# A change to a kernel

A Trainium2 kernel in Tile for eight cores. Each change is traced through the code before it is run; then its result is given, and at the end why.

## The inputs

From the reference program:

~~~python
D_MODEL = 2048
BATCH = 1
SEQ = 256
DEPTH = 1
CHUNK = 64
Q_BLOCK = 128
MIX_WIDTH = D_MODEL
EPS = 1e-6
MLA_HEADS = 8
MLA_Q_LORA = 512
MLA_KV_LORA = 256
MLA_NOPE = 128
MLA_ROPE = 64
MLA_V = 128
ROPE_BASE = 10000.0
SB_HEADS = 8
SB_DIM = 64
FOX_HEADS = 8
FOX_DIM = 64
IN_SIZES = (MLA_Q_LORA, MLA_KV_LORA, MLA_ROPE, 3 * SB_HEADS * SB_DIM, 3 * FOX_HEADS * FOX_DIM, FOX_HEADS)
IN_WIDTH = MLA_Q_LORA + MLA_KV_LORA + MLA_ROPE + 3 * SB_HEADS * SB_DIM + 3 * FOX_HEADS * FOX_DIM + FOX_HEADS
OUT_SIZES = (MLA_HEADS * MLA_V, SB_HEADS * SB_DIM, FOX_HEADS * FOX_DIM)
D_FF = 4 * D_MODEL
kernel_name = 'hybrid_mla_stickbreak_fox_block'
_drawn_inputs = setup_float32
def setup_float32(seed: int = 0) -> dict:
    key = jax.random.key(0)
    ks = jax.random.split(key, 20)
    n = jax.random.normal
    f32 = jnp.float32
    L, D = DEPTH, D_MODEL
    return {
        'x': n(ks[0], (BATCH, SEQ, D), f32),
        'c': n(ks[1], (BATCH, D), f32),
        'w_ada': n(ks[2], (L, D, 6 * D), f32) * (0.5 * D ** -0.5),
        'b_ada': n(ks[3], (L, 6 * D), f32) * 0.01,
        'norm_mix': 1.0 + 0.02 * n(ks[4], (L, D), f32),
        'w_in': n(ks[5], (L, D, IN_WIDTH), f32) * D ** -0.5,
        'q_norm': 1.0 + 0.02 * n(ks[6], (L, MLA_Q_LORA), f32),
        'w_uq': n(ks[7], (L, MLA_Q_LORA, MLA_HEADS * (MLA_NOPE + MLA_ROPE)), f32) * MLA_Q_LORA ** -0.5,
        'kv_norm': 1.0 + 0.02 * n(ks[8], (L, MLA_KV_LORA), f32),
        'w_ukv': n(ks[9], (L, MLA_KV_LORA, MLA_HEADS * (MLA_NOPE + MLA_V)), f32) * MLA_KV_LORA ** -0.5,
        'b_forget': 0.1 * n(ks[10], (L, FOX_HEADS), f32),
        'out_norm': 1.0 + 0.02 * n(ks[11], (L, MIX_WIDTH), f32),
        'w_out': n(ks[12], (L, MIX_WIDTH, D), f32) * MIX_WIDTH ** -0.5,
        'norm_ffn': 1.0 + 0.02 * n(ks[13], (L, D), f32),
        'w_ff1': n(ks[14], (L, D, D_FF), f32) * D ** -0.5,
        'w_ff2': n(ks[15], (L, D_FF, D), f32) * D_FF ** -0.5,
        'final_norm': 1.0 + 0.02 * n(ks[16], (D,), f32),
    }
def setup_float32(seed=0):
    import zlib
    import numpy as np
    out = dict(_drawn_inputs(seed))
    spreads = {}
    factors = {'b_ada': 2.997,
     'norm_mix': 8.0,
     'q_norm': 8.0,
     'kv_norm': 8.0,
     'b_forget': 8.0,
     'out_norm': 21.845,
     'norm_ffn': 16.76,
     'final_norm': 24.563}
    for name, (base, spread) in spreads.items():
        noise = np.random.default_rng([zlib.crc32(name.encode()), seed]).standard_normal(out[name].shape)
        drawn = base * np.exp(spread * noise) if base else spread * noise
        out[name] = __import__('jax').numpy.asarray(drawn.astype(out[name].dtype))
    for name, factor in factors.items():
        out[name] = (out[name] * factor).astype(out[name].dtype)
    return out
def setup_inputs():
    return {k: jnp.asarray(v).astype(jnp.bfloat16) for k, v in setup_float32(0).items()}
~~~

## The kernel

This version passes the check below.

~~~python
from contextlib import ExitStack
import numpy as np
import concourse.bass as bass
import concourse.tile as tile
from concourse import mybir
CORES = ("core_a", "core_b", "hbm")
BF = mybir.dt.bfloat16
F16 = mybir.dt.float16
F32 = mybir.dt.float32
ACT = mybir.ActivationFunctionType
OP = mybir.AluOpType
AX = mybir.AxisListType
ET = mybir.EngineType
EPS = 1e-6
NEG = -1e30
def input_shard_spec():
    return {
        "w_uq": (None, None, CORES),
        "w_ukv": (None, None, CORES),
        "w_out": (None, None, CORES),
        "norm_mix": (None, CORES),
        "norm_ffn": (None, CORES),
        "w_ff1": (None, None, CORES),
        "w_ff2": (None, CORES, None),
        "final_norm": (CORES,),
        "b_forget": (None, CORES),
    }
def rope_table():
    pos = np.arange(256, dtype=np.float32)
    inv = np.float32(10000.0) ** (-np.arange(0, 64, 2, dtype=np.float32) / np.float32(64))
    ang = pos[:, None] * inv[None, :].astype(np.float32)
    c, s = np.cos(ang).T, np.sin(ang).T
    return np.concatenate([c, c, s, s], axis=0).astype(np.float16)
def gate_rows():
    m = np.zeros((8, 128), np.float16)
    m[np.arange(8), 120 + np.arange(8)] = 1.0
    return m
def kernel(tc: tile.TileContext, ins: dict, outs: list) -> None:
    nc = tc.nc
    out = outs[0]
    V, S, G, T = nc.vector, nc.scalar, nc.gpsimd, nc.tensor
    table = nc.inline_tensor(rope_table())
    gates = nc.inline_tensor(gate_rows())
    def mm(o, lhsT, rhs, start, stop):
        return T.matmul(o, lhsT, rhs, start=start, stop=stop, skip_group_check=True)
    with ExitStack() as late:
        late.enter_context(tc.manual_schedule(engines={ET.SP, ET.PE, ET.Activation, ET.DVE, ET.Pool}))
        sp = late.enter_context(tc.sbuf_pool(name="sb", bufs=1))
        pp = late.enter_context(tc.psum_pool(name="ps", bufs=4))
        def sb(shape, dt, name):
            return sp.tile(shape, dt, name=name, tag=name)
        early = tc.sbuf_pool(name="early", bufs=1)
        ep = early.__enter__()
        def eb(shape, dt, name, tag=None, bufs=1):
            return ep.tile(shape, dt, name=name, tag=tag or name, bufs=bufs)
        def acc(name, shape=(128, 512), dt=F32):
            return pp.tile(list(shape), dt, name=name, tag="acc")
        def tmp(name, shape=(128, 512), dt=F32):
            return pp.tile(list(shape), dt, name=name, tag="tmp")
        S.preload_act_table_set("natural_log_exp_and_others")
        cb = sb([128, 16], BF, "cb")
        S.dma_start(out=cb[:], in_=ins["c"][0].rearrange("(p k) -> p k", k=16))
        wukv = sb([128, 2, 256], BF, "wukv")
        S.dma_start(out=wukv[:], in_=ins["w_ukv"][0].rearrange("(k p) n -> p k n", p=128))
        vr = sb([14, 128], BF, "vr")
        pid = nc.sync.partition_id()
        pid_v = nc.vector.partition_id()
        pid_g = nc.gpsimd.partition_id()
        chain = []
        def after(d, i):
            tc.add_manual_dep(d.ins, i.ins.name,
                              mybir.DependencyInfo(mybir.DependencyClass.Sync, mybir.DependencyReason.DATA),
                              reason="keeps the DMA queues free for an exchange")
        def ld(o, i, depth=4, hold=None):
            d = nc.sync.dma_start(out=o, in_=i)
            if len(chain) >= depth:
                after(d, chain[-depth])
            if hold is not None:
                after(d, hold)
            chain.append(d)
            return d
        xo = sb([128, 2, 256], BF, "xo")
        nc.sync.dma_start(out=xo[:], in_=ins["x"][0].rearrange("(t p) n -> p t n", p=128)[:, :, bass.ds(pid * 256, 256)])
        wada = ins["w_ada"][0].rearrange("(p k) n -> p k n", k=16)
        def ada_tile(blk):
            return eb([128, 16, 256], BF, f"wa{blk}", tag="wa", bufs=4)
        def ada_load(blk, k0=0, k1=16, step=4, **kw):
            for k in range(k0, k1, step):
                ld(wa[blk][:, k:min(k + step, k1), :], wada[:, k:min(k + step, k1), bass.ds(pid * 256 + blk * 2048, 256)], **kw)
        wa = {b: ada_tile(b) for b in (1, 0)}
        pid_s = nc.scalar.partition_id()
        bada = ins["b_ada"][0].rearrange("(b n) -> b n", b=6)
        for j in range(2):
            S.dma_start(out=vr[2 + 6 * j:8 + 6 * j, :], in_=bada[:, bass.ds(pid_s * 256 + j * 128, 128)])
        S.dma_start(out=vr[0:2, :], in_=ins["norm_mix"][0].rearrange("(k p) -> k p", p=128))
        for k0, k1 in ((0, 8), (8, 13), (13, 16)):
            for b in (1, 0):
                ada_load(b, k0, k1, k1 - k0, depth=99)
        win = ins["w_in"][0].rearrange("(r j p) n -> p j r n", p=128, j=2)
        wm = eb([128, 2, 8, 128], BF, "wm")
        for j in range(2):
            ld(wm[:, j, :, :], win[:, j, :, bass.ds(pid * 128 + ((pid + 1) >> 3) * 2888, 128)], depth=99)
        w3 = eb([128, 2, 8, 384], BF, "w3")
        wuq = sb([128, 4, 256], BF, "wuq")
        gsel = sb([128, 1], F16, "gsel")
        vr2 = sb([4, 128], BF, "vr2")
        gr = sb([8, 128], BF, "gr")
        V.memset(gr[:], 1.0)
        bfg = sb([128, 1], BF, "bfg")
        cs = sb([128, 256], F16, "cs")
        wo = sb([128, 16, 256], BF, "wo")
        w1 = sb([128, 8, 2, 1024], BF, "w1")
        w1src = ins["w_ff1"][0].rearrange("(r j p) n -> p r j n", p=128, j=2)
        w2a = sb([128, 8, 1024], BF, "w2a")
        w2src = ins["w_ff2"][0].rearrange("(k p) n -> p k n", p=128)
        def w2_load(dst, n):
            for k in (0, 2, 4, 6):
                ld(dst[:, k:k + 2, (n % 2) * 512:(n % 2) * 512 + 512], w2src[:, k:k + 2, n * 512:(n + 1) * 512])
        def w3_load(j, hold):
            for r0 in (0, 4):
                ld(w3[:, j, r0:r0 + 4, :], win[:, j, r0:r0 + 4, bass.ds(pid * 384 + 832, 384)], hold=hold)
                hold = None
        def loads_attention(hold):
            ld(wuq[:, :, 0:192], ins["w_uq"][0].rearrange("(k p) n -> p k n", p=128), hold=hold)
            nc.sync.dma_start(out=cs[:], in_=table[:, :])
            wa[2] = ada_tile(2)
            ada_load(2, 0, 12)
        def wo_load(b, hold=None):
            if b:
                ld(wo[b * 64 - 64:b * 64, 8:16, :],
                   ins["w_out"][0, 512 + b * 512:1024 + b * 512, :].rearrange("(r p) n -> p r n", p=64), hold=hold)
                return
            for r0 in (0, 4):
                ld(wo[:, r0:r0 + 4, :], ins["w_out"][0, r0 * 128:r0 * 128 + 512, :].rearrange("(r p) n -> p r n", p=128))
        def loads_rest(hold):
            ada_load(2, 12, 16, hold=hold)
            wa[4] = ada_tile(4)
            ada_load(4)
            wo_load(0)
            wo_load(1)
            wo_load(2)
            wa[3] = ada_tile(3)
            ada_load(3, 0, 4)
        def w1_load(j, rs, hold=None):
            for r in rs:
                ld(w1[:, r, j, :], w1src[:, r, j, :], hold=hold)
                hold = None
        def loads_ffn(hold):
            w1_load(0, range(2, 8), hold)
            w1_load(1, range(8))
            w2_load(w2a, 0)
            w2_load(w2a, 1)
        def select(t, pat, base, mul, op, f):
            G.affine_select(out=t, in_=t, pattern=pat, compare_op=op, fill=f, base=base, channel_multiplier=mul)
        def const(shape, dt, name, fill, sel=()):
            t = sb(shape, dt, name)
            G.memset(t[:], fill)
            for a in sel:
                select(t[:], *a)
            return t
        a2s = sb([128, 8, 128], F16, "a2s")
        V.memset(a2s[:], 0.0)
        eps = sb([128, 1], F32, "eps")
        V.memset(eps[:], EPS)
        one1 = sb([128, 1], F32, "one1")
        V.memset(one1[:], 1.0)
        ones = sb([128, 128], BF, "ones")
        V.memset(ones[:], 1.0)
        ident = const([128, 128], BF, "ident", 1.0, [([[-1, 128]], 0, 1, OP.is_equal, 0.0)])
        ident16 = sb([128, 128], F16, "ident16")
        V.tensor_copy(ident16[:], ident[:])
        filler = a2s[:].rearrange("p s n -> p (s n)")[:, 0:256]
        ssx_all = sb([128, 8, 2], F32, "ssx_all")
        h_all = [sb([128, 8, 256], F16, f"h_all{j}") for j in range(2)]
        pg = sb([128, 8, 256], F16, "pg")
        ssp_all = sb([128, 2, 256], BF, "ssp_all")
        a2r = sb([128, 8, 128], F16, "a2r")
        ob_all = sb([128, 8, 256], BF, "ob_all")
        oa_all = sb([128, 8, 256], BF, "oa_all")
        ss_all = sb([128, 2, 256], BF, "ss_all")
        rs_all = [sb([128, 8, 256], BF, f"rs_all{h}") for h in range(2)]
        ss3_all = [sb([128, 8, 3], F32, f"ss3_all{h}") for h in range(2)]
        yfin = [sb([128, 8, 258], BF, f"yfin{h}") for h in range(2)]
        y_all = [t[:, :, 0:257] for t in yfin]
        fin = [t[:, :, 0:256] for t in yfin]
        shm_all = sb([128, 8, 2], BF, "shm_all")
        shared = [shm_all, ssx_all, *h_all, pg, ssp_all, a2r, ob_all, oa_all, ss_all, *rs_all, *ss3_all, *yfin]
        G.memset(ssp_all[:], 0.0)
        G.memset(ss_all[:], 0.0)
        with tc.collective(replica_groups=[list(range(8))], sems=25, shared_outs=[t[:] for t in shared]) as cc:
            sems = list(cc.sems)
            def send(dst, src, repeat=None, rearrange=None):
                sem = sems.pop(0)
                inc = cc.remote_dma_broadcast_einops(dst, src, remote_sem=sem, repeat=repeat, rearrange=rearrange)
                cc.wait_inc(sem, inc, acquire=[dst])
            GATHER = "R p f -> S p R f"
            SCATTER = "R p S f -> S p R f"
            ssx = sb([128, 2], F32, "ssx")
            for t in range(2):
                xj = sb([128, 256], BF, f"xj{t}")
                V.scalar_tensor_tensor(out=xj[:], in0=xo[:, t, :], scalar=1.0, in1=xo[:, t, :], op0=OP.mult, op1=OP.mult,
                                       accum_out=ssx[:, t:t + 1])
            send(ssx_all[:], ssx[:], repeat=GATHER)
            nones = const([128, 128], BF, "nones", -1.0)
            mcaus = const([128, 128], BF, "mcaus", 0.0, [([[-1, 128]], 0, 1, OP.is_ge, NEG)])
            mchunk = const([128, 128], BF, "mchunk", 0.0)
            G.memset(mchunk[0:64, 64:128], NEG)
            mstrict = const([128, 128], BF, "mstrict", 0.0, [([[1, 128]], 0, -1, OP.is_gt, NEG)])
            nrev = const([128, 128], BF, "nrev", -1.0, [([[-1, 128]], 0, 1, OP.is_ge, 0.0)])
            ptri = sb([128, 256], F16, "ptri")
            G.memset(ptri[:], 1.0)
            select(ptri[:, 0:128], [[1, 128]], 0, -1, OP.is_ge, 0.0)
            ce = sb([128, 16], F32, "ce")
            S.activation(ce[:], cb[:], ACT.Exp, scale=-1.0)
            V.tensor_scalar_add(ce[:], ce[:], 1.0)
            V.reciprocal(ce[:], ce[:])
            ca = sb([128, 16], F16, "ca")
            V.tensor_mul(ca[:], ce[:], cb[:])
            mps = acc("mps")
            def mod_steps(k0, k1):
                for k in range(k0, k1):
                    for j in range(4):
                        mm(mps[:, j:j + 1], wa[1 - j // 2][:, k, (j % 2) * 128:(j % 2) * 128 + 128], ca[:, k:k + 1],
                           k == 0 and j == 0, k == 15)
            mod_steps(0, 8)
            rx = sb([128, 2], F32, "rx")
            V.reduce_sum(rx[:], ssx_all[:].rearrange("p r t -> p t r"), axis=AX.X)
            S.activation(rx[:], rx[:], ACT.Ln, scale=1.0 / 2048, bias=eps[:])
            S.activation(rx[:], rx[:], ACT.Exp, scale=-0.5)
            S.dma_start(out=gr[0:4, :], in_=ins["q_norm"][0].rearrange("(k p) -> k p", p=128))
            S.dma_start(out=gr[4:6, :], in_=ins["kv_norm"][0].rearrange("(k p) -> k p", p=128))
            S.dma_start(out=vr2[2:4, :], in_=ins["norm_ffn"][0].rearrange("(k p) -> k p", p=128))
            S.dma_start(out=bfg[:], in_=ins["b_forget"][:, :].to_broadcast([128, 1]))
            S.dma_start(out=gsel[:], in_=gates[bass.ds(pid_s, 1), :].rearrange("o p -> p o"))
            onorm = ins["out_norm"]
            S.dma_start(out=vr2[0:1, :], in_=onorm[:, bass.ds(pid_s * 128, 128)])
            S.dma_start(out=vr2[1:2, :].rearrange("o (a n) -> o a n", a=2),
                        in_=onorm[:, 1024:2048].rearrange("o (a n) -> o a n", a=2)[:, :, bass.ds(pid_s * 64, 64)])
            xs = sb([128, 2, 256], F16, "xs")
            for t in range(2):
                V.tensor_scalar(xs[:, t, :], xo[:, t, :], rx[:, t:t + 1], None, op0=OP.mult)
            xsp = tmp("xsp", (128, 1024), F16)
            for j in range(2):
                for t in range(2):
                    T.transpose(xsp[:, j * 256 + t * 128:j * 256 + (t + 1) * 128], xs[:, t, j * 128:(j + 1) * 128], ident16[:])
            xsT = sb([128, 2, 256], F16, "xsT")
            V.tensor_copy(xsT[:], xsp[:, 0:512].rearrange("p (j n) -> p j n", j=2))
            vtp = tmp("vtp", (128, 1024), BF)
            T.transpose(vtp[:, 0:14], vr[:], ident[0:14, 0:14])
            vc = sb([128, 14], F32, "vc")
            V.tensor_copy(vc[:], vtp[:, 0:14])
            def bcol(b):
                return vc[:, 2 + b:14:6]
            madd = sb([128, 4], F32, "madd")
            V.tensor_scalar(madd[:, 0:2], bcol(1), 1.0, None, op0=OP.add)
            V.tensor_copy(madd[:, 2:4], bcol(0))
            mmul = sb([128, 4], F32, "mmul")
            V.memset(mmul[:, 2:4], 1.0 / 64)
            V.tensor_scalar(mmul[:, 0:2], vc[:, 0:2], 1.0 / 64, None, op0=OP.mult)
            mod_steps(8, 16)
            modc = sb([128, 4], F32, "modc")
            V.tensor_add(modc[:], mps[:, 0:4], madd[:])
            V.tensor_mul(modc[:], modc[:], mmul[:])
            def h_of(j):
                ho = sb([128, 256], F16, f"ho{j}")
                op = V.tensor_scalar(ho[:], xsT[:, j, :], modc[:, j:j + 1], modc[:, 2 + j:3 + j], op0=OP.mult, op1=OP.add)
                send(h_all[j][:], ho[:], repeat=GATHER)
                return op
            w3_load(0, h_of(0))
            w3_load(1, None)
            xop = tmp("xop", (128, 1024), BF)
            for j in range(2):
                for t in range(2):
                    T.transpose(xop[:, j * 256 + t * 128:j * 256 + (t + 1) * 128], xo[:, t, j * 128:(j + 1) * 128], ident[:])
            xoT = sb([128, 2, 256], F32, "xoT")
            V.tensor_copy(xoT[:], xop[:, 0:512].rearrange("p (j n) -> p j n", j=2))
            h_of(1)
            rot = sb([128, 128], BF, "rot")
            G.memset(rot[:], 0.0)
            rh = rot[0:64, :]
            for a in [([[-1, 128]], 0, 1, OP.not_equal, 1.0),
                                                   ([[-1, 128]], 96, 1, OP.not_equal, 1.0)]:
                select(rh, *a)
            select(rot[0:64, 64:128], [[-1, 64]], -32, 1, OP.not_equal, -1.0)
            twice = const([128, 128], BF, "twice", 0.0)
            for base in (0, 64, -64):
                select(twice[:], [[-1, 128]], base, 1, OP.not_equal, 1.0)
            blk = const([128, 128], BF, "blk", 0.0)
            G.memset(blk[0:64, 0:64], 1.0)
            G.memset(blk[64:128, 64:128], 1.0)
            ones8 = const([128, 128], BF, "ones8", 0.0)
            G.memset(ones8[0:8, :], 1.0)
            fones = const([128, 128], BF, "fones", 1.0)
            G.memset(fones[:, 0:64], 0.0)
            epsb = const([128, 1], F32, "epsb", EPS)
            G.memset(epsb[64:128, :], 0.0)
            q3 = [sb([128, 256], F16, f"q3{i}") for i in range(2)]
            k3 = [sb([128, 256], F16, f"k3{i}") for i in range(2)]
            for t in (*q3, *k3):
                G.memset(t[64:128, :], 0.0)
            tsel = sb([128, 130], BF, "tsel")
            G.memset(tsel[:], 0.0)
            G.memset(tsel[0:4, 0:1], 0.5)
            G.memset(tsel[0:6, 1:130], 1.0)
            G.memset(tsel[0:4, 1:130], 0.0)
            vb = const([128, 4, 128], BF, "vb", 0.0)
            warm = tmp("warm")
            for i in range(15):
                mm(warm[:, 0:256], ident16[:], filler, i == 0, i == 14)
            KS = [(j, r) for j in range(2) for r in range(8)]
            pm = acc("pm")
            p3 = [acc(f"p3{i}") for i in range(3)]
            p3.append(tmp("p3b"))
            def pm_step(k):
                j, r = KS[k]
                mm(pm[:, 0:256], wm[:, j, r, :], h_all[j][:, r, :], k == 0, k == 15)
            def p3_step(k, i):
                j, r = KS[k]
                if i < 2:
                    mm(p3[i][:, 0:256], w3[:, j, r, i * 128:(i + 1) * 128], h_all[j][:, r, :], k == 0, k == 15)
                    return
                for t in range(2):
                    mm(p3[2 + t][:, 0:128], w3[:, j, r, 256:384], h_all[j][:, r, t * 128:(t + 1) * 128], k == 0, k == 15)
            for k in range(8):
                pm_step(k)
            vtg = tmp("vtg", (128, 1024), BF)
            T.transpose(vtg[:, 0:8], gr[:], ident[0:8, 0:8])
            gc = sb([128, 8], F32, "gc")
            V.tensor_copy(gc[:], vtg[:, 0:8])
            gown = sb([128, 1], F32, "gown")
            V.tensor_copy(gown[:], gc[:, bass.ds(pid_v, 1)])
            nbf = sb([128, 1], F32, "nbf")
            V.tensor_scalar(nbf[:], bfg[:], -1.0, None, op0=OP.mult)
            for k in range(4):
                for i in range(3):
                    p3_step(k, i)
            for k in range(8, 16):
                pm_step(k)
            pmb = sb([128, 256], F16, "pmb")
            last = V.tensor_scalar(pmb[:], pm[:, 0:256], gown[:], None, op0=OP.mult)
            send(pg[:], pmb[:], repeat=GATHER)
            loads_attention(last)
            sqp = sb([128, 256], BF, "sqp")
            S.square(sqp[:], pm[:, 0:256])
            for k in (4, 5, 6, 7, 8, 9):
                if k == 6:
                    sst = tmp("sst")
                    mm(sst[:, 0:256], ones[:], sqp[:], True, True)
                    sso = sb([1, 2, 256], BF, "sso")
                    S.copy(sso[:, 0, :], sst[0:1, 0:256])
                    V.tensor_sub(sso[:, 1, :], sst[0:1, 0:256], sso[:, 0, :])
                    send(ssp_all[0:8], sso[:], repeat="R p a f -> S (R p) a f")
                for i in range(3):
                    p3_step(k, i)
            vtp2 = tmp("vtp2", (128, 1024), BF)
            T.transpose(vtp2[:, 0:4], vr2[:], ident[0:4, 0:4])
            vc2 = sb([128, 4], F32, "vc2")
            V.tensor_copy(vc2[:], vtp2[:, 0:4])
            for i in range(3):
                for k in range(10, 16):
                    p3_step(k, i)
            G.tensor_scalar(wuq[:, :, 192:224], wuq[:, :, 160:192], -1.0, None, op0=OP.mult)
            G.tensor_copy(wuq[:, :, 224:256], wuq[:, :, 128:160])
            puts = []
            def put(eng, pid_e, i, half, t):
                src = p3[i][:, t * 128:(t + 1) * 128] if i < 2 else p3[2 + t][:, 0:128]
                rows = slice(64 * t, 64 * t + 64)
                dst = a2s[rows, bass.ds((pid_e * 6 + 2 * i + half) & 7, 1), :]
                op = (V.tensor_copy if eng is V else S.copy)(dst, src[64 * half:64 * half + 64, :].unsqueeze(1))
                for o, e, u in puts:
                    if e is not eng and u == t:
                        tc.declare_no_dep(op.ins, o.ins, reason="different slots")
                puts.append((op, eng, t))
                return op
            for t in range(2):
                for half in range(2):
                    put(V, pid_v, 0, half, t)
                    put(S, pid_s, 1, half, t)
            for half in range(2):
                put(V, pid_v, 2, half, 0)
                s2 = put(S, pid_s, 2, half, 1)
            last = s2
            send(a2r[:], a2s[:], rearrange=SCATTER)
            loads_rest(last)
            TILES = ((0, 128), (128, 256))
            st = tmp("st")
            gt = acc("gt")
            rp = tmp("rp")
            kps = acc("kps")
            qps = acc("qps")
            vps = acc("vps")
            z = tmp("z")
            fs = tmp("fs")
            for t in range(2):
                mm(gt[:, t:t + 1], pg[:, 7, t * 128:(t + 1) * 128], gsel[:], t == 0, True)
            mm(gt[:, 256:512], rot[:], pg[:, 6, :], False, True)
            for a in range(2):
                mm(st[:, 256:512], tsel[:, 2:130], ssp_all[:, a, :], a == 0, a == 1)
            for k in range(4):
                mm(rp[:, 0:256], wuq[:, k, 128:256], pg[:, k, :], k == 0, k == 3)
            rkb = sb([128, 256], F32, "rkb")
            S.activation(rkb[:], st[:, 256:512], ACT.Ln, scale=4096.0 / 256, bias=eps[:])
            S.activation(rkb[:], rkb[:], ACT.Exp, scale=-0.5)
            rk = sb([128, 256], F16, "rk")
            V.tensor_mul(rk[:], gt[:, 256:512], cs[:])
            fx = sb([128, 2], F32, "fx")
            V.tensor_scalar(fx[:], gt[:, 0:2], -64.0, nbf[:], op0=OP.mult, op1=OP.add)
            for k in range(4):
                mm(qps[:, 0:256], wuq[:, k, 0:128], pg[:, k, :], k == 0, k == 3)
            for k in range(2):
                mm(kps[:, 0:256], wukv[:, k, 0:128], pg[:, 4 + k, :], k == 0, k == 1)
            mm(st[:, 0:256], twice[:], rk[:], False, True)
            rq = sb([128, 256], F16, "rq")
            V.tensor_mul(rq[:], rp[:, 0:256], cs[:])
            fa = sb([128, 2], F32, "fa")
            S.activation(fa[:], fx[:], ACT.Abs)
            S.activation(fa[:], fa[:], ACT.Exp, scale=-1.0)
            qnT = sb([128, 256], F16, "qnT")
            S.copy(qnT[:], qps[:, 0:256])
            S.activation(fa[:], fa[:], ACT.Ln, bias=one1[:])
            rkk = sb([128, 256], F16, "rkk")
            S.copy(rkk[:], st[:, 0:256])
            for t in range(2):
                for a in range(2):
                    mm(gt[:, 8 + 2 * t:10 + 2 * t], ssp_all[:, a, t * 128:(t + 1) * 128], tsel[:, 0:2], False, a == 1)
            knT = sb([128, 256], F16, "knT")
            V.tensor_mul(knT[:], kps[:, 0:256], rkb[:])
            rc = sb([128, 4], F32, "rc")
            S.activation(rc[:], gt[:, 8:12], ACT.Ln, scale=4096.0 / 256, bias=eps[:])
            S.activation(rc[:], rc[:], ACT.Exp, scale=-0.5)
            ms_ = tmp("msc")
            for t, (lo, n) in enumerate(TILES):
                mm(ms_[:, lo + n - 128:lo + n], ident[:], mchunk[:], t == 0, False)
            for t in range(2):
                mm(z[:, 256 * t:256 * t + 128], ident[:], mstrict[:], t == 0, False)
            for t, (lo, n) in enumerate(TILES):
                qs = slice(t * 128, (t + 1) * 128)
                mm(ms_[:, lo:lo + n], rq[:, qs], rkk[:, 0:n], False, False)
                mm(ms_[:, lo:lo + n], qnT[:, qs], knT[:, 0:n], False, True)
            def got(t, p, rows=slice(0, 128)):
                e = ((p + 2) >> 3, (p >> 2) + 1, (((p + 6) >> 3) & 1) + 2)[t % 3]
                return a2r[rows, bass.ds(e + 4 * (t // 3), 1), :].squeeze(1)
            v3 = [sb([128, 128], F16, f"v3{i}") for i in range(2)]
            def kq(i, eng, p, parts=((0, 0), (0, 1), (1, 0), (1, 1))):
                for a, h in parts:
                    dst, t, c = ((k3, 3 * i + 1, 32.0), (q3, 3 * i, 16.0))[a]
                    eng.tensor_scalar(dst[i][0:64, h * 128:(h + 1) * 128], got(t, p, slice(64 * h, 64 * h + 64)), c, None,
                                      op0=OP.mult)
            lf = sb([128, 2], F32, "lf")
            V.scalar_tensor_tensor(out=lf[:], in0=fx[:], scalar=0.0, in1=fa[:], op0=OP.max, op1=OP.add)
            kq(0, V, pid_v, ((0, 0), (0, 1)))
            lfh = sb([128, 2, 2], F16, "lfh")
            V.tensor_copy(lfh[:, 0, :], lf[:])
            kq(0, V, pid_v, ((1, 0), (1, 1)))
            V.tensor_sub(lfh[:, 1, :], lf[:], lfh[:, 0, :])
            kq(1, G, pid_g)
            mm(z[:, 0:256], k3[0][:, 0:128], q3[0][:], False, False)
            mm(z[:, 256:384], k3[0][:, 128:256], q3[0][:, 128:256], False, False)
            for t, (lo, n) in enumerate(TILES):
                mm(fs[:, lo + n - 128:lo + n], ident[:], mcaus[:], t == 0, False)
            for i in range(2):
                f0, f1 = (lfh[:, i, t:t + 1].to_broadcast([128, 128]) for t in range(2))
                mm(fs[:, 0:128], f0, ptri[:, 0:128], False, False)
                mm(fs[:, 128:384], f0, ptri[:], False, False)
                mm(fs[:, 256:384], f1, ptri[:, 0:128], False, False)
            for t in range(2):
                for k in range(2):
                    mm(vps[:, t * 128:(t + 1) * 128], pg[:, 4 + k, t * 128:(t + 1) * 128], wukv[:, k, 128:256], k == 0 and t == 0, k == 1)
            qsc = sb([128, 2], F32, "qsc")
            V.tensor_scalar(qsc[:], rc[:, 0:4:2], float(4096 * 192.0 ** -0.5), None, op0=OP.mult)
            for i in range(2):
                G.tensor_copy(v3[i][:], got(3 * i + 2, pid_g))
            def sm_max(sc, scale, name):
                mx = sb([128, 2], F32, name + "mx")
                for t, (lo, n) in enumerate(TILES):
                    V.reduce_max(mx[:, t:t + 1], sc[:, lo:lo + n], axis=AX.X)
                if scale is None:
                    V.tensor_scalar(mx[:], mx[:], -1.0, None, op0=OP.mult)
                else:
                    V.scalar_tensor_tensor(out=mx[:], in0=mx[:], scalar=-1.0, in1=scale[:], op0=OP.mult, op1=OP.mult)
                return mx
            def sm_exp(sc, mx, scale, name):
                pb = sb([128, 384], BF, name + "pb")
                for t, (lo, n) in enumerate(TILES):
                    S.activation(pb[:, lo:lo + n], sc[:, lo:lo + n], ACT.Exp, bias=mx[:, t:t + 1],
                                 scale=1.0 if scale is None else scale[:, t:t + 1])
                return pb
            pts = tmp("pts", (128, 1024), BF)
            def sm_t(pb, lo, name):
                for i in range(3):
                    T.transpose(pts[:, lo + i * 128:lo + (i + 1) * 128], pb[:, i * 128:(i + 1) * 128], ident[:])
                pT = sb([128, 384], BF, name + "pT")
                V.tensor_copy(pT[:], pts[:, lo:lo + 384])
                return pT
            last_op = [None]
            def weigh(o, v, w, first, final):
                mm(o[:, 0:256], v(0), w[:, 0:256], first, False)
                mm(o[:, 128:256], v(1), w[:, 256:384], False, final)
            def head_sq(o, l, name):
                so = sb([128, 256], BF, name + "so")
                l2 = sb([128, 256], BF, name + "l2")
                if name == "m":
                    S.square(so[:], o[:, 0:256])
                S.activation(l2[:], l[:, 0:256], ACT.Square, scale=EPS ** 0.5)
                if name == "b":
                    S.square(so[:], o[:, 0:256])
                return so, l2
            def head_stat(o, so, l2, onesm):
                mm(o[:, 256:512], onesm[:], l2[:], False, False)
                mm(o[:, 256:512], onesm[:], so[:], False, True)
            def head_rsqrt(o, n, name, **kw):
                rn = sb([128, 256], F32, name + "rn")
                S.activation(rn[:], o[:, 256:512], ACT.Ln, scale=1.0 / n, **kw)
                return rn
            def head_norm(o, rn, gcol, name):
                S.activation(rn[:], rn[:], ACT.Exp, scale=-0.5)
                oT = sb([128, 256], BF, name + "oT")
                last_op[0] = V.scalar_tensor_tensor(out=oT[:], in0=o[:, 0:256], scalar=gcol, in1=rn[:], op0=OP.mult, op1=OP.mult)
                return oT
            mmx = sm_max(ms_, qsc, "m")
            vsc = sb([128, 4], F32, "vsc")
            V.tensor_scalar(vsc[:], rc[:], 64.0, None, op0=OP.mult)
            ze = sb([128, 384], F32, "ze")
            S.activation(ze[:], z[:, 0:384], ACT.Abs)
            mpb = sm_exp(ms_, mmx, qsc, "m")
            S.activation(ze[:], ze[:], ACT.Exp, scale=-1.0)
            S.activation(ze[:], ze[:], ACT.Ln, bias=one1[:])
            for t, (lo, n) in enumerate(TILES):
                mm(fs[:, lo:lo + n], q3[1][:, t * 128:(t + 1) * 128], k3[1][:, 0:n], False, True)
            vtok = acc("vtok", (128, 8, 64))
            for i in range(2):
                mm(vtok[:, 2 * i:2 * i + 2, :].rearrange("p t f -> p (t f)"), v3[i][:], ident16[:], i == 0, True)
            vm = sb([128, 2, 128], BF, "vm")
            for t in range(2):
                V.tensor_scalar(vm[:, t, :], vps[:, t * 128:(t + 1) * 128], vsc[:, 2 * t + 1:2 * t + 2], None, op0=OP.mult)
            fpb = sb([128, 384], BF, "fpb")
            def fpb_put(t):
                lo, n = TILES[t]
                S.activation(fpb[:, lo:lo + n], fs[:, lo:lo + n], ACT.Exp, bias=fmx[:, t:t + 1])
            mp2 = acc("mp2")
            def mod_cols(lo, w, mp2=mp2, k0=0, k1=16):
                for i in range(2):
                    for k in range(k0, k1):
                        mm(mp2[:, lo + i:lo + i + 1], w[:, k, i * 128:i * 128 + 128], ca[:, k:k + 1], False, k == 15)
            def busy(n, mp2=mp2, start=False):
                for i in range(n):
                    mm(mp2[:, 256:512], ident16[:], filler, start and i == 0, True)
            busy(1, start=True)
            mpT = sm_t(mpb, 0, "m")
            fmx = sm_max(fs, None, "f")
            def vb_put(i):
                V.tensor_scalar(vb[:, 2 * i:2 * i + 2, i * 64:i * 64 + 64], vtok[:, 2 * i:2 * i + 2, :], 64.0, None, op0=OP.mult)
            vb_put(0)
            spb = sb([128, 384], BF, "spb")
            V.scalar_tensor_tensor(out=spb[:], in0=z[:, 0:384], scalar=0.0, in1=ze[:], op0=OP.max, op1=OP.add)
            vb_put(1)
            busy(2)
            oa = acc("oa")
            ob = acc("ob")
            fsums = acc("fsums")
            busy(2)
            weigh(oa, lambda t: vm[:, t, :], mpT, True, True)
            weigh(ms_, lambda t: ones[:], mpT, True, True)
            sq_a = head_sq(oa, ms_, "m")
            fpb_put(0)
            fpb_put(1)
            mod_cols(2, wa[4], k1=8)
            head_stat(oa, *sq_a, ones)
            mm(z[:, 0:384], nrev[:], spb[:], False, False)
            mm(z[:, 128:256], nones[:], spb[:, 256:384], False, True)
            fpT = sm_t(fpb, 384, "f")
            rn_m = head_rsqrt(oa, 128, "m")
            ab = sb([128, 384], BF, "ab")
            S.activation(ab[:], z[:, 0:384], ACT.Exp)
            oaT = head_norm(oa, rn_m, vc2[:, 0:1], "m")
            send(oa_all[:], oaT[:], repeat=GATHER)
            ada_load(3, 4, 9, 5, hold=last_op[0])
            mod_cols(0, wa[2])
            weigh(fsums, lambda t: fones[:], fpT, True, True)
            weigh(ob, lambda t: vb[:, 2 + t, :], fpT, True, False)
            weigh(ob, lambda t: vb[:, t, :], ab, False, True)
            sq_b = head_sq(ob, fsums, "b")
            mod_cols(2, wa[4], k0=8)
            head_stat(ob, *sq_b, blk)
            ga = sb([128, 2], F32, "ga")
            V.tensor_add(ga[:], mp2[:, 0:2], bcol(2))
            am = sb([128, 2], F32, "am")
            V.scalar_tensor_tensor(out=am[:], in0=mp2[:, 2:4], scalar=1.0, in1=bcol(4), op0=OP.add, op1=OP.add)
            V.tensor_mul(am[:], am[:], vc2[:, 2:4])
            gaa = sb([128, 2], F32, "gaa")
            V.tensor_mul(gaa[:], ga[:], am[:])
            xoa = sb([128, 2, 256], F32, "xoa")
            for j in range(2):
                V.tensor_scalar(xoa[:, j, :], xoT[:, j, :], am[:, j:j + 1], None, op0=OP.mult)
            obT = head_norm(ob, head_rsqrt(ob, 64, "b", bias=epsb[:]), vc2[:, 1:2], "b")
            send(ob_all[:], obT[:], repeat=GATHER)
            ada_load(3, 9, 16, 4, hold=last_op[0])
            w1_load(0, range(1))
            for n in (0, 512):
                ld(w1[:, 1, 0, n:n + 512], w1src[:, 1, 0, n:n + 512])
            mp4 = tmp("mp4")
            busy(8, mp4, True)
            yj = [sb([128, 256], BF, f"yj{j}") for j in range(2)]
            shm = sb([128, 2], BF, "shm")
            xp = [acc(f"xp{j}") for j in range(2)]
            for j in range(2):
                for r in range(8):
                    mm(xp[j][:, 0:256], wo[:, r, j * 128:(j + 1) * 128], oa_all[:, r, :], r == 0, False)
            x2T = sb([128, 2, 256], F32, "x2T")
            sq2 = sb([128, 2, 256], BF, "sq2")
            x2h = sb([128, 2, 2, 256], BF, "x2h")
            x2 = sb([128, 2, 256], F32, "x2")
            def xp_b(j, rs):
                for r in rs:
                    mm(xp[j][:, 0:256], wo[:, 8 + r, j * 128:(j + 1) * 128], ob_all[:, r, :], False, r == 7)
            def y_of(j, lo=0, hi=256):
                V.scalar_tensor_tensor(out=yj[j][:, lo:hi], in0=xp[j][:, lo:hi], scalar=gaa[:, j:j + 1],
                                       in1=xoa[:, j, lo:hi], op0=OP.mult, op1=OP.add)
                if j == 0:
                    send(y_all[j][:, :, lo:hi], yj[j][:, lo:hi], repeat=GATHER)
            def x2_of(j):
                V.scalar_tensor_tensor(out=x2T[:, j, :], in0=xp[j][:, 0:256], scalar=ga[:, j:j + 1], in1=xoT[:, j, :],
                                       op0=OP.mult, op1=OP.add)
                S.copy(x2h[:, 0, j, :], x2T[:, j, :])
                S.square(sq2[:, j, :], x2T[:, j, :])
            def x2_low(j):
                V.tensor_sub(x2h[:, 1, j, :], x2T[:, j, :], x2h[:, 0, j, :])
            xp_b(0, range(8))
            y_of(0, 0, 128)
            x2_of(0)
            V.scalar_tensor_tensor(out=yj[0][:, 128:256], in0=xp[0][:, 128:256], scalar=gaa[:, 0:1],
                                   in1=xoa[:, 0, 128:256], op0=OP.mult, op1=OP.add)
            mod_cols(0, wa[3], mp4, 0, 12)
            xp_b(1, range(3))
            mod_cols(0, wa[3], mp4, 12, 16)
            loads_ffn(V.tensor_add(shm[:], mp4[:, 0:2], bcol(3)))
            x2_low(0)
            send(shm_all[:], shm[:], repeat=GATHER)
            send(y_all[0][:, :, 128:256], yj[0][:, 128:256], repeat=GATHER)
            for i in range(2):
                G.tensor_copy(y_all[i][:, :, 256:257], shm_all[:, :, i:i + 1])
            xp_b(1, range(3, 8))
            y_of(1)
            up = [(acc if f < 4 else tmp)(f"up{f}") for f in range(8)]
            def x2_back(j, ts=(0, 1)):
                for t in ts:
                    u = up[5 - 3 * j + t][:, 257:385] if len(ts) == 2 or t == 0 else acc("x2p")[:, 0:128]
                    for a in range(2):
                        mm(u, x2h[:, a, j, t * 128:(t + 1) * 128], ident[:], a == 0 and j <= t, a == 1)
                    S.copy(x2[:, t, j * 128:(j + 1) * 128], u)
            x2_back(0)
            x2_of(1)
            x2_low(1)
            early.__exit__(None, None, None)
            lp = late.enter_context(tc.sbuf_pool(name="late", bufs=1, reuse_waits="tile"))
            cur = [16448 + 8192]
            def lb(shape, dt, name, off=None):
                if off is None:
                    off = cur[0]
                    cur[0] += (int(np.prod(shape[1:])) * (4 if dt == F32 else 2) + 63) // 64 * 64
                return lp.tile(shape, dt, name=name, tag=name, offset=off)
            w2b = lb([128, 8, 1024], BF, "w2b", 0)
            wa[5] = lb([128, 16, 256], BF, "wa5", 16448)
            w2_load(w2b, 2)
            w2_load(w2b, 3)
            fnb = lb([128, 256], BF, "fnb")
            ld(fnb[:], ins["final_norm"][:].unsqueeze(0).to_broadcast([128, 256]))
            ada_load(5, 0, 8)
            ada_load(5, 8, 16)
            x3 = [lb([128, 256], F32, f"x3{h}") for h in range(2)]
            yf = [lb([128, 256], BF, f"yf{h}") for h in range(2)]
            j3 = [lb([128, 256], BF, f"j3{h}") for h in range(2)]
            uT = lb([128, 8, 256], BF, "uT")
            part = [lb([128, 8, 256], BF, f"part{h}") for h in range(2)]
            def ff1(j, rs, fs_):
                for r in rs:
                    for f in fs_:
                        mm(up[f][:, 0:257], w1[:, r, j, f * 128:(f + 1) * 128], y_all[j][:, r, :], j + r == 0, (j, r) == (1, 7))
            F = range(8)
            FIRST = (((0,), (0, 1, 2, 4, 7)), ((1,), (0, 1, 2)), ((0,), (5, 6, 3)), ((1,), (3, 4, 7, 5, 6)))
            for lo, hi in ((0, 128), (128, 257)):
                for rs, fs_ in FIRST:
                    for r in rs:
                        for f in fs_:
                            mm(up[f][:, lo:hi], w1[:, r, 0, f * 128:(f + 1) * 128], y_all[0][:, r, lo:hi],
                               r + lo == 0 and f not in (5, 6), False)
            ssr = sb([1, 2, 256], BF, "ssr")
            for t in range(2):
                cols = slice(t * 128, (t + 1) * 128)
                for j in range(2):
                    mm(up[t][:, 257:385], ones[:], sq2[:, j, cols], False, j == 1)
                V.tensor_copy(ssr[:, 0, cols], up[t][0:1, 257:385])
                V.tensor_sub(ssr[:, 1, cols], up[t][0:1, 257:385], ssr[:, 0, cols])
            send(ss_all[0:8], ssr[:], repeat="R p a f -> S (R p) a f")
            send(y_all[1][:, :, 0:256], yj[1][:], repeat=GATHER)
            x2_back(1, (0,))
            ff1(0, range(2, 4), (4, 5, 6, 7, 2, 3))
            ff1(0, range(2, 4), (0, 1))
            ff1(0, range(4, 8), F)
            rfb = sb([128, 2, 128], F32, "rfb")
            for i in range(2):
                for a in range(2):
                    mm(up[4 + 3 * i][:, 257:385], ones8[:], ss_all[:, a, i * 128:(i + 1) * 128], False, a == 1)
            for i in range(2):
                S.activation(rfb[:, i, :], up[4 + 3 * i][:, 257:385], ACT.Ln, scale=1.0 / 2048, bias=eps[:])
            S.activation(rfb[:], rfb[:], ACT.Exp, scale=-0.5)
            rfb = rfb[:].rearrange("p i n -> p (i n)")
            ff1(1, range(4), F)
            bf = sb([128, 8], F32, "bf")
            uts = {}
            uts_ = [lb([128, 256], F32, f"ut{i}") for i in range(8)]
            def square(f):
                u = uts[f][:]
                if f in (0, 2, 4):
                    G.tensor_mul(uT[:, f, :], u, u)
                elif f in (3, 6):
                    S.square(uT[:, f, :], u)
                else:
                    V.tensor_mul(uT[:, f, :], u, u)
            for f in range(8):
                if f == 0:
                    ff1(1, range(4, 7), (1, 0))
                ff1(1, range(4 if f > 1 else 7, 8), [f])
                ut = uts_[f % 4]
                V.tensor_mul(ut[:], up[f][:, 0:256], rfb)
                V.tensor_copy(bf[:, f:f + 1], up[f][:, 256:257])
                uts[f] = uts_[4 + f % 4]
                if f == 4:
                    square(3)
                S.activation(uts[f][:], ut[:], ACT.Relu, bias=bf[:, f:f + 1])
                if f > 1 and f != 5:
                    square(f - 2)
            square(6)
            square(7)
            gmb = uts_[0]
            def ff2_rows(*ns, between=None):
                fps = {n: acc(f"fp0{n}") for n in ns}
                for ks in (range(6), range(6, 8)):
                    if between and 6 in ks:
                        between()
                    for n in ns:
                        w, c = (w2a, w2b)[n // 2], (n % 2) * 512
                        for k in ks:
                            mm(fps[n][:], uT[:, k, 0:128], w[:, k, c:c + 512], k == 0, k == 7)
                for n in ns:
                    src = fps[n][:].rearrange("p (s n) -> p s n", s=2)
                    if n == 3:
                        V.tensor_copy(part[0][:, 6:8, :], src)
                        continue
                    V.tensor_copy(part[0][:, 2 * n:2 * n + 1, :], src[:, 0:1, :])
                    S.copy(part[0][:, 2 * n + 1:2 * n + 2, :], src[:, 1:2, :])
            PIECES = (slice(0, 64), slice(64, 128), slice(128, 208), slice(208, 256))
            def ff2_cols(q, halves=(0, 1), between={}):
                cols = PIECES[q]
                for half in halves:
                    fp = (acc, tmp)[half](f"fp1{q}{half}", (128, 4, 128))
                    fp = fp[:, 0:4, 0:cols.stop - cols.start]
                    for k in range(8):
                        if (half, k) in between:
                            between[half, k]()
                        mm(fp, uT[:, k, 128:256], (w2a, w2b)[half][:, k, :].rearrange("p (d n) -> p d n", d=4)[:, :, cols],
                           k == 0, k == 7)
                    (S.copy if half or q > 1 else V.tensor_copy)(part[1][:, 4 * half:4 * half + 4, cols], fp)
            ss3 = [sb([128, 3], F32, f"ss3{h}") for h in range(2)]
            V.memset(ss3[0][:, 1:3], 0.0)
            def finish_x(h, rd, cols, i):
                V.tensor_mul(x3[h][:, cols], rd, gmb[:, cols])
                V.tensor_add(x3[h][:, cols], x3[h][:, cols], x2[:, h, cols])
                if i == 2:
                    V.scalar_tensor_tensor(out=j3[h][:, cols], in0=x3[h][:, cols], scalar=1.0, in1=x3[h][:, cols], op0=OP.mult,
                                           op1=OP.mult, accum_out=ss3[h][:, i:i + 1])
                else:
                    S.activation(j3[h][:, cols], x3[h][:, cols], ACT.Square, accum_out=ss3[h][:, i:i + 1])
                V.tensor_mul(yf[h][:, cols], x3[h][:, cols], fnb[:, cols])
            def s3_of(h):
                s3 = sb([128, 1], F32, f"s3{h}")
                V.reduce_sum(s3[:], ss3_all[h][:], axis=AX.XY)
                S.activation(s3[:], s3[:], ACT.Ln, scale=1.0 / 2048, bias=eps[:])
                S.activation(s3[:], s3[:], ACT.Exp, scale=-0.5)
                return s3[:]
            def scale_out(h, r0, r1, s3, q, eng=V):
                if eng is S:
                    S.mul(part[h][:, r0:r1, :], fin[h][:, r0:r1, :], s3)
                else:
                    V.tensor_scalar(part[h][:, r0:r1, :], fin[h][:, r0:r1, :], s3, None, op0=OP.mult)
                q.dma_start(out=out[0, h * 128:(h + 1) * 128, r0 * 256:r1 * 256],
                            in_=part[h][:, r0:r1, :].rearrange("p r n -> p (r n)"))
            ff2_rows(0, 1)
            ff2_cols(0, (0,))
            ff2_rows(2)
            ff2_rows(3, between=lambda: ff2_cols(1, (0,)))
            for lo in (0, 128):
                send(rs_all[0][:, :, lo:lo + 128], part[0][:, :, lo:lo + 128], rearrange=SCATTER)
            ff2_cols(0, (1,))
            gmp = acc("gmp")
            gmc = sb([128, 2], F16, "gmc")
            def gm_cols():
                for i in range(2):
                    for k in range(16):
                        mm(gmp[:, i:i + 1], wa[5][:, k, i * 128:i * 128 + 128], ca[:, k:k + 1], i + k == 0, k == 15)
                for i in range(2):
                    S.activation(gmc[:, i:i + 1], gmp[:, i:i + 1], ACT.Identity, bias=vc[:, 7 + 6 * i:8 + 6 * i])
            def gm_row():
                for i in range(2):
                    mm(gmp[:, 256 + i * 128:384 + i * 128], gmc[:, i:i + 1].to_broadcast([128, 128]), ident16[:], False, True)
                S.copy(gmb[:], gmp[:, 256:512])
            ff2_cols(1, (1,), between={(1, 7): gm_cols})
            rd0 = uts_[5]
            for lo, hi in ((0, 64), (128, 256)):
                V.reduce_sum(rd0[:, lo:hi], rs_all[0][:, :, lo:hi].rearrange("p r f -> p f r"), axis=AX.X)
            t4 = uts_[1][:].rearrange("p (r f) -> p r f", r=4)
            t2 = uts_[2][:, 0:128].rearrange("p (r f) -> p r f", r=2)
            G.tensor_add(t4, rs_all[0][:, 0:4, 64:128], rs_all[0][:, 4:8, 64:128])
            G.tensor_add(t2, t4[:, 0:2, :], t4[:, 2:4, :])
            G.tensor_add(rd0[:, 64:128], t2[:, 0, :], t2[:, 1, :])
            send(rs_all[1][:, :, 0:128], part[1][:, :, 0:128], rearrange=SCATTER)
            def first_half():
                finish_x(0, rd0[:], slice(0, 256), 0)
                send(fin[0][:, :, 0:160], yf[0][:, 0:160], repeat=GATHER)
            ff2_cols(2, between={(0, 3): gm_row, (1, 0): first_half})
            send(rs_all[1][:, :, 128:208], part[1][:, :, 128:208], rearrange=SCATTER)
            send(ss3_all[0][:], ss3[0][:], repeat=GATHER)
            send(fin[0][:, :, 160:256], yf[0][:, 160:256], repeat=GATHER)
            rd1 = uts_[6]
            V.reduce_sum(rd1[:, 0:128], rs_all[1][:, :, 0:128].rearrange("p r f -> p f r"), axis=AX.X)
            ff2_cols(3)
            x2_back(1, (1,))
            send(rs_all[1][:, :, 208:256], part[1][:, :, 208:256], rearrange=SCATTER)
            finish_x(1, rd1[:, 0:128], slice(0, 128), 0)
            send(fin[1][:, :, 0:128], yf[1][:, 0:128], repeat=GATHER)
            def finish_last(i, cols):
                rd = (acc, tmp, acc)[i](f"rd1{i}")
                for r in range(8):
                    mm(rd[:, cols], ident[:], rs_all[1][:, r, cols], r == 0, r == 7)
                finish_x(1, rd[:, cols], cols, i)
            s30 = s3_of(0)
            finish_last(1, slice(128, 208))
            scale_out(0, 0, 2, s30, nc.sync, S)
            send(fin[1][:, :, 128:208], yf[1][:, 128:208], repeat=GATHER)
            finish_last(2, slice(208, 256))
            send(ss3_all[1][:], ss3[1][:], repeat=GATHER)
            send(fin[1][:, :, 208:256], yf[1][:, 208:256], repeat=GATHER)
            for r0, r1, eng in ((4, 6, V), (6, 8, V), (2, 4, S)):
                scale_out(0, r0, r1, s30, nc.sync, eng)
            s31 = s3_of(1)
            here = sb([128, 4], BF, "here")
            V.tensor_copy(here[:], fin[1][:, 7, 0:256:64])
            for i, (r0, r1) in enumerate(((0, 2), (2, 4), (4, 6), (6, 8))):
                scale_out(1, r0, r1, s31, S if i % 2 else nc.sync)
~~~

## The check

Each version is built for the chip and then run in the instruction-level simulator with its race detector on. The run must end, and the outputs must be finite and agree with the reference within bounds. A version can fail by a data race, a semaphore race, a deadlock, NaN or inf, wrong values, a read of memory that it has not written, or a refusal by the build. The simulator fills memory that was never written with NaN and refuses most reads of bytes that still belong to an earlier tile. Tile gives a tile its slot at its first write; tiles of one tag take their slots in the order in which the code first writes them, while other ready work may be reordered; a deadlock over slots is found when the kernel is built.

## Change 1, to the kernel above

~~~diff
--- before.py
+++ after.py
@@ -185,8 +185,6 @@
         fin = [t[:, :, 0:256] for t in yfin]
         shm_all = sb([128, 8, 2], BF, "shm_all")
         shared = [shm_all, ssx_all, *h_all, pg, ssp_all, a2r, ob_all, oa_all, ss_all, *rs_all, *ss3_all, *yfin]
-        G.memset(ssp_all[:], 0.0)
-        G.memset(ss_all[:], 0.0)
         with tc.collective(replica_groups=[list(range(8))], sems=25, shared_outs=[t[:] for t in shared]) as cc:
             sems = list(cc.sems)
             def send(dst, src, repeat=None, rearrange=None):
@@ -201,6 +199,7 @@
                 V.scalar_tensor_tensor(out=xj[:], in0=xo[:, t, :], scalar=1.0, in1=xo[:, t, :], op0=OP.mult, op1=OP.mult,
                                        accum_out=ssx[:, t:t + 1])
             send(ssx_all[:], ssx[:], repeat=GATHER)
+            G.memset(ssp_all[:], 0.0)
             nones = const([128, 128], BF, "nones", -1.0)
             mcaus = const([128, 128], BF, "mcaus", 0.0, [([[-1, 128]], 0, 1, OP.is_ge, NEG)])
             mchunk = const([128, 128], BF, "mchunk", 0.0)
@@ -290,6 +289,7 @@
             G.memset(blk[64:128, 64:128], 1.0)
             ones8 = const([128, 128], BF, "ones8", 0.0)
             G.memset(ones8[0:8, :], 1.0)
+            G.memset(ss_all[:], 0.0)
             fones = const([128, 128], BF, "fones", 1.0)
             G.memset(fones[:, 0:64], 0.0)
             epsb = const([128, 1], F32, "epsb", EPS)
~~~

### Trace

1. Diff, hunk by hunk.
 - Hunk 1 removes `G.memset(ssp_all[:], 0.0)` and `G.memset(ss_all[:], 0.0)`, which stood before `tc.collective(...)`.
 - Hunk 2 adds the `ssp_all` memset right after `send(ssx_all[:], ...)`, inside the collective.
 - Hunk 3 adds the `ss_all` memset after `ones8`, before `fones`.
 - Both buffers are [128, 2, 256] BF in SBUF. No tag, shape, pool, PSUM bank or count of `sems` changes.

2. Local users of `ssp_all`. The exchange `send(ssp_all[0:8], sso[:], ...)` lands one row per core in rows 0 to 7. The reads are `mm(st[:, 256:512], tsel[:, 2:130], ssp_all[:, a, :], ...)` and `mm(gt[:, 8 + 2 * t:10 + 2 * t], ssp_all[:, a, ...], ...)`. Both contract over 128 partitions. Rows 8 to 127 get only the memset, which still precedes the reads in the text, so no NaN is left under the zero rows of `tsel`.

3. Local users of `ss_all`. `send(ss_all[0:8], ssr[:], ...)` fills rows 0 to 7, and `mm(up[4 + 3 * i][:, 257:385], ones8[:], ss_all[:, a, ...])` reads all 128. Rows 8 to 127 are zero from the memset. The memset precedes send and read in program order.

4. Legality and slots. A Pool memset of SBUF is legal. Both names are in `shared_outs`. Does an entry need a local write first? `h_all`, `pg` and `a2r` have none before the collective. A local write inside also has a counterpart: `G.tensor_copy(y_all[i][:, :, 256:257], ...)`, though that column receives no remote write.

5. Main question: can a peer's remote row land before or during the local memset? The old order put the zeros before the collective was entered. Now the memset is inside, and `wait_inc(sem, inc, acquire=[dst])` orders local work after arrival but does not hold a peer's write back. An order must come from the exchange chain.

6. Chain for `ssp_all`, core A zeroing and core B writing. B's `sso` comes from `sst`, from `sqp`, from all 16 `pm_step` calls. Trips k = 0, 7 and 15 read `h_all[0]` slots 0 and 7 and `h_all[1]` slot 7; all eight senders' slots are needed. So B's row leaves only after A's two `ho` sends have reached B. The question becomes whether A's memset precedes A's `h_all` sends.

7. In A's text it does: the memset follows the `ssx` send, with `nones`, `mcaus`, `mchunk`, `mstrict`, `nrev` and `ptri` before `h_of(0)`. If sends issue from Pool, the memset is ahead in that queue. Issue alone is not completion: the Trainium skill's GPSIMD page says consecutive Pool instructions are not a barrier between the Q7 cores. But `mcaus` is memset and then selected in place, so a dependent Pool pair lies after the `ssp_all` memset and before the send; a wait on the `mcaus` memset's Pool count also covers the older memset.

8. If sends issue from another engine, is there a dataflow edge? `ho` comes from V, through `xsT`, `modc` and `ident16`; the Pool result there is `ident`, older than the memset. No data edge exists. The issuing engine of `remote_dma_broadcast_einops` is not printed. The layout of Pool work around the sends, such as constants placed after `send(ssx_all...)` and after `h_of(1)`, fits Pool as issuer but does not prove it.

9. Chain for `ss_all`. B's `ssr` needs `sq2`, from `x2T`, from `xp`, which reads every slot of `ob_all`. A's `obT` depends on `fs`, whose matmul reads `q3[1]` and `k3[1]`, written by `kq(1, G, pid_g)`, a Pool operation after the memset. PE's wait on that later Pool count covers the `ss_all` memset, so the order closes whichever engine sends.

10. Neighbours. The `ssp_all` memset now delays the Pool constants slightly, and the `ss_all` memset sits between `ones8` and `fones`; neither reads a value from them. The first reads come after `pg` arrives. No wait belonging to another buffer went with the removed lines, and semaphore pops stay in the same order, so no cycle or changed increment follows.

11. Forecast: `ss_all` is ordered by data. The riskiest access is the `ssp_all` memset against peers' rows 0 to 7, closed by the `h_all` round trip if Pool order reaches the sends. A data race is the main alternative, resting on an unprinted issuer. A pass is the more likely outcome.

Verdict before the run: it passes the check (chance of passing: 69 in 100).

### Result

The version passed the check.

## Why change 1 passed

A near version failed with a data race:

~~~text
concourse.bass_interp.WorkerRaceCondition: Worker process crashed during simulation: 1 (exit code 1), 2 (exit code 1), 3 (exit code 1), 4 (exit code 1), 5 (exit code 1), 6 (exit code 1), 7 (exit code 1), 8 (exit code 1)
Worker 1 raised bass_rust.RaceCondition: Multi-core race on ssp_all_165: prior op issued by core 0, current op issued by core 5 (detected on core 0)
WRITE(ssp_all_165) without proper synchronization with prior op WRITE(ssp_all_165) which is core 0 Pool instruction #32, but this WRITE is only synchronized with core 0 Pool instructions through #17.
[cut]
~~~

From that version to this one:

~~~diff
--- before.py
+++ after.py
@@ -200,4 +200,5 @@
                                        accum_out=ssx[:, t:t + 1])
             send(ssx_all[:], ssx[:], repeat=GATHER)
+            G.memset(ssp_all[:], 0.0)
             nones = const([128, 128], BF, "nones", -1.0)
             mcaus = const([128, 128], BF, "mcaus", 0.0, [([[-1, 128]], 0, 1, OP.is_ge, NEG)])
@@ -289,5 +290,4 @@
             ones8 = const([128, 128], BF, "ones8", 0.0)
             G.memset(ones8[0:8, :], 1.0)
-            G.memset(ssp_all[:], 0.0)
             G.memset(ss_all[:], 0.0)
             fones = const([128, 128], BF, "fones", 1.0)
~~~

The place most likely to break is the zeroing of `ssp_all`, which now runs after the collective has begun. Peers push `sso` into rows 0 to 7 of it, and `cc.wait_inc` only orders this core's later uses of the buffer, so it keeps no peer's write away from the memset.

What orders them is an earlier exchange. A peer's `sso` comes from `sqp`, hence from all sixteen `pm_step` matmuls, which read every slot of both `h_all` buffers. So it can leave only after this core's `h_all` pushes arrived. `G.memset(ssp_all[:], 0.0)` now stands ahead of both, and so does the in-place `mcaus` pair after it, whose wait likely covers it (step 7).

The near version had that memset after `ones8`, behind `h_of(1)`. Its message reports the missing order: core 5's write was synchronized with core 0's Pool only through #17, while the memset was #32. From the `rot` memset to `ones8` the code prints 13 Pool instructions, so #17 fits a point at or before the second `h_all` send (likely; the numbering is not printed). The deciding rule comes from the message and code: a send that a peer waited for orders it with a memset ahead of that send if a wait or an explicit drain ahead of the send covers the memset, and not with a memset behind that send.

`ss_all` keeps the late place in both versions; one route for its order runs from `kq(1, G, pid_g)`, through `fs` and `obT`, to the `ob_all` send.

On a chip. No chip run of this version is shown, and a pass in the simulator leaves that open.

The trace in hindsight. The forecast was right. Step 6 decided it, with step 7: the peers' `sso` needs this core's `h_all` sends, and the memset comes ahead of them. Step 8's doubt about the issuing engine, which rested on a line not printed, is largely settled: the near message counts the peer's knowledge in Pool instructions and stops at #17, although nothing in the dataflow of `ho` carries a Pool result newer than `ident`. The pass agrees with step 9's route for `ss_all`, whose memset is later than both `h_all` sends, but does not single it out, since a Pool wait ahead of the `ob_all` send that covers the memset would also suffice. Step 7's detail, that the in-place `mcaus` pair supplies a completion wait, is a guess about the built waits that neither run shows.

To carry over. When the initialising memset of a remotely written buffer moves inside a collective, find the earlier exchange that each peer must receive before its write, and check that the memset, and a wait or an explicit drain that covers it, stand ahead of this core's send of it.
